# A change to a kernel

A Trainium2 kernel in raw Bass. Each change is traced through the code before it is run; then its result is given, and at the end why.

## The inputs

From the reference program:

~~~python
D_MODEL = 1024
BATCH = 1
SEQ = 512
DEPTH = 2
DEC_BATCH = 8
DEC_SEQ = 4
PAST_LEN = 4096
PAGE_SIZE = 128
N_EVEN = (DEPTH + 1) // 2
N_ODD = DEPTH // 2
ALPHA = (2 * DEPTH) ** 0.25
BETA = (8 * DEPTH) ** -0.25
LN_EPS = 1e-5
A_HEADS = 8
A_HD = 64
A_W = A_HEADS * A_HD
LORA_W = 64
LORA_A = 64
LORA_G = 128
RWKV_SIZES = (A_W, A_W, A_W, LORA_W, LORA_A, LORA_G)
RWKV_COLS = sum(RWKV_SIZES)
GN_EPS = 64e-5
B_HEADS = 8
QK_NOPE = 64
QK_ROPE = 32
V_HD = 64
Q_LORA = 384
KV_LORA = 256
MLA_SIZES = (Q_LORA, KV_LORA, QK_ROPE)
MLA_COLS = sum(MLA_SIZES)
IN_E = RWKV_COLS + MLA_COLS
MIX_E = A_W + B_HEADS * V_HD
SM_SCALE = (QK_NOPE + QK_ROPE) ** -0.5
ROPE_BASE = 10000.0
Q_BLOCK = 128
C_HEADS = 8
C_DK = 64
C_DV = 128
MIX_O = C_HEADS * C_DV
MLSTM_SIZES = (C_HEADS * C_DK, C_HEADS * C_DK, MIX_O, MIX_O, C_HEADS, C_HEADS)
IN_O = sum(MLSTM_SIZES)
MLSTM_CHUNK = 64
GATE_CAP = 15.0
N_KEYS = 128
N_EXPERTS = N_KEYS * N_KEYS
PEER_HEADS = 8
PEER_QDIM = 256
PEER_TOPK = 16
~~~

The reference program's inputs, by name, type and shape:

~~~text
x_prompt: float32 [1, 512, 1024]
x_sample: float32 [8, 4, 1024]
cache_ckv: float32 [1, 320, 128, 256]
cache_kpe: float32 [1, 320, 128, 32]
page_table: int32 [8, 32]
state_shift: float32 [1, 8, 1024]
state_wkv: float32 [1, 8, 8, 64, 64]
state_mlstm_c: float32 [1, 8, 8, 128, 64]
state_mlstm_n: float32 [1, 8, 8, 64]
state_mlstm_m: float32 [1, 8, 8]
w_in_e: float32 [1, 1024, 2464]
mu_e: float32 [1, 1792]
w0_e: float32 [1, 512]
w2_e: float32 [1, 64, 512]
a0_e: float32 [1, 512]
a2_e: float32 [1, 64, 512]
g2_e: float32 [1, 128, 512]
kk_e: float32 [1, 512]
ka_e: float32 [1, 512]
rk_e: float32 [1, 8, 64]
lnx_w_e: float32 [1, 512]
lnx_b_e: float32 [1, 512]
q_norm_e: float32 [1, 384]
w_uq_e: float32 [1, 384, 768]
kv_norm_e: float32 [1, 256]
w_uk_e: float32 [1, 256, 8, 64]
w_uv_e: float32 [1, 256, 8, 64]
w_out_e: float32 [1, 1024, 1024]
w_in_o: float32 [1, 1024, 3088]
b_i_o: float32 [1, 8]
b_f_o: float32 [1, 8]
mh_norm_o: float32 [1, 1024]
w_out_o: float32 [1, 1024, 1024]
peer_wq: float32 [2, 1024, 2048]
peer_k1: float32 [2, 128, 128]
peer_k2: float32 [2, 128, 128]
peer_u: float32 [2, 16384, 1024]
peer_v: float32 [2, 16384, 1024]
ln1_g: float32 [2, 1024]
ln1_b: float32 [2, 1024]
ln2_g: float32 [2, 1024]
ln2_b: float32 [2, 1024]
~~~

## The kernel

This version passes the check below. Parts that the changes do not touch are left out, as marked.

~~~python
from contextlib import ExitStack, contextmanager
import numpy as np
import concourse.bass as bass
from concourse import mybir
ALU = mybir.AluOpType
ACT = mybir.ActivationFunctionType
F32 = mybir.dt.float32
U32 = mybir.dt.uint32
AX = mybir.AxisListType.X
P = 128
D = 1024
KD = D // P
SEQ = 512
NB = 8
NS = 4
TILES = SEQ // P + 1
SAMP = TILES - 1
SEG = 16
NSEG = P // SEG
TOK = SEQ + NB * NS
H = 8
HD = 64
AW = H * HD
PAIRS = H // 2
RW = 3 * AW + 64 + 64 + 128
QL, KV, RP = 384, 256, 32
INE = RW + QL + KV + RP
DV = 128
INO = 2 * AW + 2 * H * DV + 2 * H
NPAGE, PAGE = 32, 128
# ... lines 31 to 35 left out
PH, PK = 8, 16
HK = PH * PK
CAP = 15.0
def constants():
# ... lines 40 to 42 left out
    real = (r % SEG >= 1) & (r % SEG <= NS)
# ... lines 44 to 46 left out
    before, upto = same & (row < col), same & (row <= col)
    same64 = row // 64 == col // 64
    c["mr"] = np.concatenate([before, same64 & (row <= col)], 1)
    c["kr"] = np.concatenate([same64 & (row < col), same64 & (row <= col)], 1)
    c["mks"] = np.concatenate([before, upto], 1)
    c["after16"] = same & (row > col)
    c["off64"] = same64 & (row // SEG > col // SEG)
    c["after64"] = same64 & (row > col)
    c["pair"] = row // HD == col // HD
    c["fold"] = row % HD == np.arange(HD)[None, :]
    c["half_of_row"] = row // 64 == np.arange(2)[None, :]
# ... lines 58 to 65 stand in the diff
    c["causal_s"] = np.where(same & (col <= row) & real[None, :], 0.0, NEG)
    c["last"] = (row == P - 1) & (col >= 0)
    c["last_s"] = row == SEG * (col // SEG) + NS
    c["newest"] = (row == SEG * np.arange(NSEG)[None, :] + NS)
    c["causal"] = np.where(col <= row, 0.0, NEG)
    pos = np.concatenate([np.arange(SEQ), PAST + np.arange(P) % SEG - 1.0])
    inv = (np.float32(10000.0) ** (-np.arange(0, RP, 2, dtype=np.float32) / np.float32(RP))).astype(np.float32)
    ang = pos.astype(np.float32)[:, None] * inv[None, :]
    lay = lambda a: a.reshape(TILES, P, RP // 2).transpose(1, 0, 2).reshape(P, -1)
    c["cos"], c["sin"] = lay(np.cos(ang)), lay(np.sin(ang))
    q = r % NS
    s = np.arange(SEG)
    c["newmask"] = np.where((s[None, :] >= 1) & (s[None, :] <= q[:, None] + 1), 0.0, NEG)
    return {k: np.ascontiguousarray(v, dtype=np.float32) for k, v in c.items()}
CONST_COLS = {k: v.shape[1] for k, v in constants().items()}
CONST_AT, _n = {}, 0
for _k, _w in CONST_COLS.items():
    CONST_AT[_k] = _n
    _n += _w
SETS = {"base": ("ident", "iota"), "rwkv": ("mr", "real"), "mla": ("causal", "newmask"), "mlstm": ("seg_of_row", "causal")}
# ... lines 86 to 91 stand in the diff
    def sb(self, name, shape, dt=F32):
        return self.ctx.enter_context(self.nc.sbuf_tensor(f"{self.name}_{name}", shape, dt))
    def banks(self, name, n=1):
        return self.ctx.enter_context(self.nc.psum_tensor(f"{self.name}_{name}", [P, n, 512], F32))
    def sem(self, name):
        s = self.nc.alloc_semaphore(f"{self.name}_{name}")
        self.sems.append(s)
        return s
# ... lines 100 to 107 left out
class Chain:
    def __init__(self, eng, sem):
        self.eng, self.sem, self.n, self.at = eng, sem, 0, {}
    def __call__(self, ins):
        self.n += 1
        ins.then_inc(self.sem, 1)
        self.eng.wait_ge(self.sem, self.n)
    def tag(self, name, ins):
        self.n += 1
        ins.then_inc(self.sem, 1)
        self.at[name] = self.n
    def need(self, name):
        self.eng.wait_ge(self.sem, self.at[name])
def mid(ap, n):
    return ap.unsqueeze(1).to_broadcast([ap.shape[0], n, ap.shape[1]])
def last(ap, n):
    return ap.unsqueeze(2).to_broadcast([ap.shape[0], ap.shape[1], n])
def project(nc, name, w_dram, n_cols, xT, out):
    chunks = [(a, min(512, n_cols - a)) for a in range(0, n_cols, 512)]
    with Stage(nc, name) as st:
        w = st.sb("w", [P, 2, KD, 512])
        acc = st.banks("acc", 4)
        w_in = [st.sem(f"w_loaded{i}") for i in range(2)]
        tile_done = st.sem("tile_multiplied")
        kept = [st.sem("kept_by_vector"), st.sem("kept_by_scalar")]
        wv = w_dram.rearrange("(k p) n -> p k n", p=P)
        with nc.Block() as block:
            @block.sync
            def _(sp):
                for n, (a, m) in enumerate(chunks):
                    if n >= 2:
                        sp.wait_ge(tile_done, TILES * (n - 1))
                    sp.dma_start(w[:, n % 2, :, 0:m], wv[:, :, a:a + m]).then_inc(w_in[n % 2], 16)
            @block.tensor
            def _(pe):
                for n, (a, m) in enumerate(chunks):
                    pe.wait_ge(w_in[n % 2], 16 * (n // 2 + 1))
                    for t in range(TILES):
                        i = n * TILES + t
                        if i >= 4:
                            pe.wait_ge(kept[i % 2], (i - 4) // 2 + 1)
                        for k in range(KD):
                            mm = nc.tensor.matmul(acc[:, i % 4, 0:m], xT[:, k, t * P:(t + 1) * P],
                                                  w[:, n % 2, k, 0:m], start=k == 0, stop=k == KD - 1)
                        mm.then_inc(tile_done, 1)
            def keep(eng, copy, par):
                for n, (a, m) in enumerate(chunks):
                    for t in range(TILES):
                        i = n * TILES + t
                        if i % 2 == par:
                            eng.wait_ge(tile_done, i + 1)
                            copy(out[:, t, a:a + m], acc[:, i % 4, 0:m]).then_inc(kept[par], 1)
            @block.vector
            def _(dve):
                keep(dve, nc.vector.tensor_copy, 0)
# ... lines 163 to 171 stand in the diff
            a = arena[:, used[0]:used[0] + n]
            used[0] += n
            return a
        prev = part(RW)
        row = {n: part(RW if n == "mu" else AW) for n in ("mu", "w0", "a0", "kk", "ka", "rk")}
        z_s, logd, kk, kp, tmp, e_in, e_neg, kt = (part(AW) for _ in range(8))
        states = arena[:, 0:4096].rearrange("p (b q x) -> p b q x", b=NB, q=PAIRS)
        PTs = arena[:, 4096:6144].rearrange("p (a c x) -> p a c x", a=2, c=NSEG)
        bexp = [arena[:, 6144 + i * 2048:7168 + i * 2048].rearrange("p (c x) -> p c x", c=NSEG) for i in range(2)]
        kexp = [arena[:, 7168 + i * 2048:8192 + i * 2048].rearrange("p (c x) -> p c x", c=NSEG) for i in range(2)]
        row |= {n: sb("row_" + n, [P, AW]) for n in ("lnw", "lnb")}
        wa2, g2 = sb("wa2", [P, AW]), sb("g2", [P, AW])
        lwaT, lgT = sb("lwaT", [P, P]), sb("lgT", [P, P])
        a_s, g_s, e_ex = sb("a", [P, AW]), sb("g", [P, AW]), sb("e_ex", [P, AW])
        e_rev, kend = sb("e_rev", [P, 2, AW]), sb("kend", [P, 2, AW])
        e_chunk = sb("e_chunk", [P, PAIRS * NSEG])
# ... lines 188 to 204 stand in the diff
        rows_in, prev_in, s_in = sem("rows_loaded"), sem("previous_rows"), sem("sample_states_loaded")
        prev_zero, last_in, out_s = sem("previous_zeroed"), sem("last_rows_stored"), sem("states_stored")
        mixed, lora_t, lora_in, lora_out = sem("tokens_shifted"), sem("lora_transposed"), sem("lora_inputs"), sem("lora_products")
        gates_z, gates, sq_sum, root = sem("gate_sums"), sem("gates_ready"), sem("square_sums"), sem("key_norms")
# ... lines 209 to 215 left out
        nt_mm, nt_kept, x_mm, x_kept, h_mm, h_kept = both("block_products"), both("block_products_kept"), both("solutions"), both("solutions_kept"), both("horner"), both("horner_kept")
        g_mm, g_kept, p_mm, p_kept, d_ok = sem("output_maps"), sem("output_maps_kept"), sem("transitions"), sem("transitions_kept"), sem("chunk_decays")
        s_mm, s_kept, y_mm, y_read = sem("states"), sem("states_kept"), sem("outputs"), sem("outputs_read")
        sq_ok, var_ok, dev_ok, bonus, out_ok = sem("squares_of_outputs"), sem("variances"), sem("deviations"), sem("bonus_ready"), sem("tile_done")
        p_zero, s_zero, expd, gexp, ps_kept = sem("transitions_zeroed"), sem("state_zeroed"), sem("keys_spread"), sem("queries_spread"), sem("sample_transitions_kept")
# ... lines 221 to 235 stand in the diff
                for n, src in (("lnw", A["lnx_w_e"]), ("lnb", A["lnx_b_e"])):
                    sp.dma_start(row[n][:, :], src.partition_broadcast(P)).then_inc(rows_in, 16)
# ... lines 238 to 244 stand in the diff
                    sp.dma_start(prev[0:1, :], A["last_rows"][:, t - 1, :]).then_inc(prev_in, 16)
                sp.wait_ge(mixed, TILES)
                sp.wait_ge(gates_z, 2 * TILES)
                sp.dma_start(states[:, :, :, :], A["wkv_s"].rearrange("b q p i -> p b q i")).then_inc(s_in, 16)
                sp.wait_ge(s_kept, 2 * SAMP)
                sp.dma_start(O["wkv_p"].rearrange("q p i -> p q i"), S[:, 2 * SAMP % 3, :, :]).then_inc(out_s, 16)
                for q in range(PAIRS):
# ... lines 252 to 262 stand in the diff
                    turn_(bank[:, 0, P:2 * P], proj[:, t, 3 * AW + P:RW], C["ident"]).then_inc(lora_t, 1)
                def lora_products(t):
                    pe.wait_ge(lora_in, 3 * (t + 1))
                    mmul(bank[:, 1, :], lwaT[0:64, :], wa2[0:64, :], start=True, stop=True)
# ... lines 267 to 289 left out
                half = lambda g: slice(g * HD, (g + 1) * HD)
# ... lines 291 to 369 left out
                def solutions(t, g):
# ... lines 371 to 376 left out
                    mm.then_inc(x_mm[g], 1)
# ... lines 378 to 435 left out
                def sample_pair(q):
# ... lines 437 to 446 left out
                    o = [bank[:, 2 + 2 * (q % 2) + c // 4, c % 4 * P:(c % 4 + 1) * P] for c in range(NSEG)]
                    for c in range(NSEG):
# ... lines 449 to 451 left out
                    pe.wait_ge(gexp, q + 1)
                    for c in range(NSEG):
                        mm = mmul(bank[:, 6, q * P:(q + 1) * P], qexp[q % 2][:, c, :], states[:, c, q, :], start=False, stop=q == PAIRS - 1 and c == NSEG - 1)
                    mm.then_inc(y_mm, 1)
                    pe.wait_ge(ps_kept, 2 * (q + 1))
# ... lines 457 to 467 stand in the diff
                    key_gram(t, 0)
                    key_gram(t, 1)
                    query_grams(t, 1)
                    squares(t, 0)
# ... lines 472 to 523 left out
            def _(act):
                a_, cp = nc.scalar.activation, nc.scalar.copy
                def lora_inputs(t):
                    act.wait_ge(lora_t, t + 1)
                    a_(lwaT[0:64, :], bank[0:64, 0, 0:P], ACT.Tanh).then_inc(lora_in, 1)
                    cp(lwaT[64:P, :], bank[64:P, 0, 0:P]).then_inc(lora_in, 1)
                    a_(lgT[:, :], bank[:, 0, P:2 * P], ACT.Sigmoid).then_inc(lora_in, 1)
                def gate_values(t):
                    act.wait_ge(lora_out, t + 1)
                    act.wait_ge(bonus, t)
                    cp(g_s[:, :], bank[:, 0, :]).then_inc(gates, 1)
# ... lines 535 to 541 left out
                def decay_exps(t):
                    act.wait_ge(sums, t + 1)
                    act.wait_ge(d_ok, t)
# ... lines 545 to 547 left out
                    a_(e_chunk[:, 0:n], bank[:, 0, 0:n], ACT.Exp).then_inc(exps, 1)
# ... lines 549 to 551 left out
                    a_(at, bank[:, 2, :], ACT.Exp).then_inc(exps, 1)
                    act.wait_ge(rev_sum, t + 1)
                    a_(e_rev[:, t % 2, :], bank[:, 0, :], ACT.Exp).then_inc(exps, 1)
                def keep_turned(t, which):
                    for i in which:
                        act.wait_ge(turned, 4 * t + i + 1)
                        src = bank[:, (2, 0, 1, 2)[i], :].rearrange("p (q x) -> p q x", q=PAIRS)
                        cp((arT[:, t % 2, :, 0, :], btT[:, :, :], ktT[:, :, :], arT[:, t % 2, :, 1, :])[i], src).then_inc(turned_kept, 1)
                def squares(t, g):
                    for i, x in enumerate((E_, F_)):
                        act.wait_ge(m2_mm[g], 2 * t + i + 1)
                        cp(flat3(x[:, g, :, :]), bank[:, ((6, 7), (3, 6))[g][i], :]).then_inc(m2_kept[g], 1)
                def fourths(t, g):
                    act.wait_ge(m4_mm[g], 2 * t + 1)
                    cp(flat3(M_[:, g, :, :]), bank[:, (4, 7)[g], :]).then_inc(m4_kept[g], 1)
                    act.wait_ge(m4_mm[g], 2 * t + 2)
                    act.wait_ge(one_m[g], t + 1)
                    cp(MR[g][:, :, 0, :], q4((5, 3)[g])).then_inc(m4_kept[g], 1)
                def eighths(t, g):
                    act.wait_ge(m8_mm[g], t + 1)
                    cp(flat3(E_[:, g, :, :]), bank[:, (5, 7)[g], :]).then_inc(m8_kept[g], 1)
                def block_products(t, g):
                    act.wait_ge(nt_mm[g], t + 1)
                    cp(flat3(F_[:, g, :, :]), bank[:, (5, 7)[g], :]).then_inc(nt_kept[g], 1)
                def solutions(t, g):
                    act.wait_ge(x_mm[g], t + 1)
                    cp(KR[g][:, :, 0, :], q4((6, 3)[g])).then_inc(x_kept[g], 1)
                def output_square(t):
                    act.wait_ge(y_read, t + 1)
                    a_(y2[:, :], yc[:, :], ACT.Square).then_inc(sq_ok, 1)
# ... lines 582 to 592 stand in the diff
                    if t:
                        output_square(t - 1)
                    squares(t, 1)
                    if t:
# ... lines 597 to 602 stand in the diff
                    eighths(t, 1)
                    if ahead:
                        gate_values(t + 1)
                    if t < SAMP:
                        block_products(t, 0)
                        solutions(t, 0)
                        block_products(t, 1)
                        solutions(t, 1)
                        key_norm(t + 1)
                        decay_exps(t + 1)
# ... lines 613 to 627 stand in the diff
                        G.tensor_tensor(TT[:, g, :, :], MR[g][:, :, 0, :], mid(C["ident"], PAIRS), ALU.add).then_inc(one_m[g], 1)
                    if t < SAMP:
# ... lines 630 to 636 stand in the diff
                    pch(G.tensor_tensor(h3(yb[:, :]), h3(val(t)), last(rk_sum[:, t % 2, :], HD), ALU.mult))
                    G.tensor_tensor(ya[:, :], g_s[:, :], row["lnw"][:, :], ALU.mult)
                    pch(G.tensor_tensor(yb[:, :], yb[:, :], row["lnb"][:, :], ALU.add))
# ... lines 640 to 645 stand in the diff
                ch = Chain(dve, chain)
# ... lines 647 to 658 stand in the diff
                        ch.need("shift")
                        ch.tag("shift", tt(prev, prev, row["mu"], ALU.mult))
                    else:
                        ch.need("shift")
                        tt(rw, rw, prev, ALU.add).then_inc(mixed, 1)
                rkv = lambda t: [proj[:, t, i * AW:(i + 1) * AW] for i in range(3)]
# ... lines 665 to 722 left out
                def query_masks(t, g):
                    dve.wait_ge(mr_mm[g], t + 1)
                    tt(MR[g][:, :, :, :].rearrange("p q a x -> p q (a x)"), bank[:, 4:6, :].rearrange("p a (q x) -> p (a q) x", q=2),
                       mid(C["mr" if t < SAMP else "mks"], PAIRS), ALU.mult).then_inc(mr_kept[g], 1)
                def key_masks(t, g):
                    dve.wait_ge(m_mm[g], t + 1)
                    tt(M_[:, g, :, :], q4((7, 3)[g]), mid(C["after16"], PAIRS), ALU.mult).then_inc(m_kept[g], 1 if t < SAMP else 2)
                    if t < SAMP:
                        tt(CF[:, g, :, :], q4((7, 3)[g]), mid(C["off64"], PAIRS), ALU.mult).then_inc(m_kept[g], 1)
                def value_masks(t, g):
                    dve.wait_ge(kr_mm[g], t + 1)
                    tt(KR[g][:, :, :, :].rearrange("p q a x -> p q (a x)"), bank[:, 4:6, :].rearrange("p a (q x) -> p (a q) x", q=2),
                       mid(C["kr" if t < SAMP else "mks"], PAIRS), ALU.mult).then_inc(kr_kept[g], 1)
                def right_keys(t):
                    V.tensor_copy(R[:, :, :, 0, :], at.rearrange("p (q g d) -> p g q d", g=2, d=HD)).then_inc(r_at, 1)
                def right_values(t):
                    dve.wait_ge(kv_mm, t + 1)
                    V.tensor_copy(R[:, :, :, 1, :], bank[:, 7, :].rearrange("p (g q d) -> p g q d", g=2, d=HD)).then_inc(r_kv, 1)
                def inverse(t, g, k):
# ... lines 742 to 745 left out
                    tt(flat3(TT[:, g, :, :]), flat3(TT[:, g, :, :]), bank[:, ((3, 4, 3), (6, 6, 4))[g][k], :], ALU.add).then_inc(inv[g], 1)
                def horner(t, g, k):
# ... lines 748 to 750 left out
                    if k < 2:
                        tt(M_[:, g, :, :], KR[g][:, :, 0, :], b, ALU.add).then_inc(h_kept[g], 1)
                    else:
                        for x, at_ in ((Wp, 0), (U0, HD)):
                            tt(x[:, :, g, :], KR[g][:, :, 0, at_:at_ + HD], b[:, :, at_:at_ + HD], ALU.add).then_inc(h_kept[g], 1)
                def sample_solutions(t, g):
                    dve.wait_ge(x_mm[g], t + 1)
                    for x, at_ in ((Wp, 0), (U0, HD)):
                        V.tensor_copy(x[:, :, g, :], q4((6, 3)[g])[:, :, at_:at_ + HD]).then_inc(h_kept[g], 2)
                def output_maps(t):
                    dve.wait_ge(g_mm, t + 1)
                    tt(GT[:, :, :], q4(3), arT[:, t % 2, :, 1, :], ALU.add).then_inc(g_kept, 1)
                def transitions(t, c):
                    if t == 0:
# ... lines 765 to 771 stand in the diff
                    n = 2 * t + c
                    dve.wait_ge(s_mm, n + 1)
                    tt(S[:, (n + 1) % 3, :, :], q4((7, 3)[c]), mid(C["pair"], PAIRS), ALU.mult).then_inc(s_kept, 1)
                def output_mean(t):
# ... lines 776 to 778 left out
                    ch(tsc(yn[:, 0, :], yn[:, 0, :], 1.0 / HD, None, ALU.mult))
                    tt(h3(yc[:, :]), h3(b), last(yn[:, 0, :], HD), ALU.subtract).then_inc(y_read, 1)
                def output_variance(t):
                    dve.wait_ge(sq_ok, t + 1)
                    ch(V.tensor_reduce(yn[:, 2, :], h3(y2[:, :]), AX, ALU.add))
                    tsc(yn[:, 0, :], yn[:, 2, :], 1.0 / HD, 64e-5, ALU.mult, ALU.add).then_inc(var_ok, 1)
                def output_end(t):
                    dve.wait_ge(dev_ok, t + 1)
                    ch(V.reciprocal(yn[:, 2, :], yn[:, 1, :]))
                    dve.wait_ge(y_read, t + 1)
# ... lines 789 to 809 stand in the diff
                    dve.wait_ge(ss_mm, q + 1)
                    b3 = bank[:, 2 + 2 * (q % 2):4 + 2 * (q % 2), :].rearrange("p a (c x) -> p (a c) x", x=P)
                    tt(states[:, :, q, :], b3, mid(C["pair"], NSEG), ALU.mult).then_inc(ss_kept, 1)
                    if q + 2 < PAIRS:
# ... lines 814 to 887 left out
                dve.wait_ge(out_ok, TILES)
def mla(nc, C, A, proj, mix, O):
    QH = 64 + RP
    ROWS = H * NS
    GB = P // ROWS
    JP = 4
# ... lines 894 to 897 left out
    KR = KV + RP
    ORDER = [SAMP] + list(range(SAMP))
    with Stage(nc, "mla") as st:
        sb, sem = st.sb, st.sem
# ... lines 902 to 927 left out
        part, shrink, total = sb("part", [P, 2]), sb("shrink", [P, 2]), sb("total", [P, 2])
        o_s = sb("o", [P, KV])
        oT = sb("oT", [P, 2, H, NB * SEG])
        bank = st.banks("bank", 8)
# ... lines 932 to 963 left out
        def four_pages(engine, n):
            g, j, b = n // (JB * GB), n // GB % JB, n % GB
            at = (GB * g + b) * NPAGE + JP * j
# ... lines 967 to 972 left out
        with nc.Block() as block:
# ... lines 974 to 1128 left out
            def _(act):
                a_, cp = nc.scalar.activation, nc.scalar.copy
# ... lines 1131 to 1148 left out
                for pos, t in enumerate(ORDER):
# ... lines 1150 to 1164 left out
                    if t == SAMP:
                        act.wait_ge(ql, 1)
                        for k in range(3):
                            m = min(QH, KV - k * QH)
                            for i in range(2):
                                src = bank[0:m, 2 + 2 * k + i, :].rearrange("p (h b s) -> p h b s", h=4, s=SEG)[:, :, :, 1:1 + NS]
                                dst = qlT[0:m, k, :].rearrange("p (b h q) -> p h b q", h=H, q=NS)[:, 4 * i:4 * i + 4, :, :]
# ... lines 1172 to 1305 left out
GTS, DTS = (0, 1), (2, 3, 4)
TD = (SEQ // P - len(GTS)) * P + NB * NS
COL = {2: 0, 3: P, 4: 2 * P, 0: TD, 1: TD + P}
ROWS = [P] * SAMP + [NB * NS]
def turn(nc, name, C, x, xT):
    with Stage(nc, name) as st:
        bank = st.banks("bank", 4)
# ... lines 1313 to 1333 left out
    V = nc.vector
# ... lines 1335 to 1340 left out
    V.scalar_tensor_tensor(out=mv[:, 5:6], in0=mv[:, 0:1], scalar=-1.0, in1=mv[:, 4:5], op0=ALU.mult, op1=ALU.mult).then_inc(sem_sum, 1)
# ... lines 1342 to 1349 left out
def out_project(nc, name, C, mixed, w_dram, gain_dram, shift_dram, x):
    with Stage(nc, name) as st:
# ... lines 1352 to 1355 left out
        bank = st.banks("bank", 8)
# ... lines 1357 to 1359 left out
        with nc.Block() as block:
# ... lines 1361 to 1389 left out
            def _(act):
                def keep(t):
                    if t >= 2:
                        act.wait_ge(done, t - 1)
                    for i in range(2):
                        act.wait_ge(turned, 2 * t + i + 1)
                        nc.scalar.copy(mT[:, t % 2, 4 * i:4 * i + 4, :].rearrange("p a b -> p (a b)"), bank[:, (2 * t + i) % 4, :]).then_inc(kept, 1)
# ... lines 1397 to 1412 left out
GI = 4
NGRP = NK // GI
UNITS = NGRP * GI
BLK = 24
# ... lines 1417 to 1431 left out
def gathers_after():
    at = {("rank", c): 2 for c in range(2 * PH)}
# ... lines 1434 to 1439 left out
def dense_queries():
    n = 2 * PH
    items = [("q", n), ("q", n + 1), ("s", n), ("s", n + 1)]
# ... lines 1443 to 1446 left out
FRONT = dense_queries()
def middle():
    items, unit = [], sum(what == "unit" for what, _ in FRONT)
    for n, (before, after) in enumerate(((10, 6), (6, 5), (6, 5))):
# ... lines 1451 to 1460 left out
def peer(nc, layer, C, A, x):
    n = str(layer)
    with nc.sbuf_tensor("region" + n, [P, 10240], F32) as region, nc.sbuf_tensor("y" + n, [P, len(GTS), D], F32) as y:
# ... lines 1464 to 1467 left out
def peer_mix(nc, name, C, x, wq_dram, k1T_dram, k2T_dram, uT_dram, v_dram, u_rows, v_rows, hidden_dram, grids, region, y):
    NQ = 2 * PH
    with Stage(nc, name) as st:
        sb, sem = st.sb, st.sem
        used = [0]
        def part(shape, dt=F32):
# ... lines 1474 to 1499 left out
        xT = sb("xT", [P, KD, TD])
# ... lines 1501 to 1511 left out
        bank = st.banks("bank", 8)
        turned, kept_t = sem("rows_turned"), [sem("columns_kept_by_vector"), sem("columns_kept_by_scalar")]
        k_in, w_in = sem("sub_keys_loaded"), [sem("wq_loaded0"), sem("wq_loaded1")]
        q_ok, q_kept, s_ok, s_kept, s_used = sem("queries"), sem("queries_kept"), sem("scores"), sem("scores_kept"), sem("scores_ranked")
        chain, diff, expd = sem("vector_chain"), sem("gate_logits"), sem("gate_exps")
        out_ok, p_turned, p_kept, p_neg = sem("picks_ready"), sem("picks_turned"), sem("picks_kept"), sem("picks_negated")
# ... lines 1518 to 1528 left out
        with nc.Block() as block:
            @block.sync
            def _(sp):
                sp.dma_start(kT[:, 0, :], k1T_dram).then_inc(k_in, 16)
                sp.dma_start(kT[:, 1, :], k2T_dram).then_inc(k_in, 16)
                wv = wq_dram.rearrange("(k p) n -> p k n", p=P)
# ... lines 1535 to 1696 left out
            def _(act):
                a_, cp = nc.scalar.activation, nc.scalar.copy
# ... lines 1699 to 1708 left out
                def keep_turn(n):
                    t, i = TURNS[n // 2], n % 2
                    act.wait_ge(turned, n + 1)
                    dst = xg if t in GTS else xT
                    at = COL[t] - (TD if t in GTS else 0)
# ... lines 1714 to 1756 left out
                def keep_picks(n):
                    t = DTS[n]
                    at = slice(COL[t], COL[t] + ROWS[t])
# ... lines 1760 to 1818 left out
            def _(dve):
# ... lines 1820 to 1850 left out
                def keep_turn(n):
                    t, i = TURNS[n // 2], n % 2
                    dve.wait_ge(turned, n + 1)
                    dst = xg if t in GTS else xT
                    at = COL[t] - (TD if t in GTS else 0)
# ... lines 1856 to 1861 left out
                def rank(c, tiles):
                    h, half = c // 2 % PH, c % 2
# ... lines 1864 to 1910 left out
                def weigh(g):
# ... lines 1912 to 1914 left out
                    for j in range(GI):
                        w3 = w[:, g % 2, j, :].rearrange("p (b t) -> p b t", t=BLK)
                        at = (g % 2 * GI + j) * BLK
# ... lines 1918 to 1957 left out
        bank = st.banks("bank", 4)
# ... lines 1959 to 2000 left out
def mlstm(nc, C, A, proj, mix, O):
    VA = DV + 1
    PB = 3
    with Stage(nc, "mlstm") as st:
        sb, sem = st.sb, st.sem
# ... lines 2006 to 2023 left out
        bank = st.banks("bank", 8)
# ... lines 2025 to 2035 left out
        with nc.Block() as block:
# ... lines 2037 to 2051 left out
            def _(pe):
                mmul, turn_ = nc.tensor.matmul, nc.tensor.transpose
                for t in range(TILES):
# ... lines 2055 to 2084 left out
                    for h in range(H):
                        p, g = h // 2, h % 2
                        half = slice(g * 64, (g + 1) * 64)
# ... lines 2088 to 2114 left out
            def _(act):
                a_, cp = nc.scalar.activation, nc.scalar.copy
# ... lines 2117 to 2141 left out
            def _(dve):
# ... lines 2143 to 2158 left out
                tsc(lfs[:, SAMP, :], lfs[:, SAMP, :], C["real"], None, ALU.mult).then_inc(lf_ok, 1)
                h3 = lambda x: x.rearrange("p (h d) -> p h d", h=H)
                def begin(t):
# ... lines 2162 to 2165 left out
                    tt(big[:, :, :], mid(C["ident"], H), last(e[:, :], P), ALU.mult).then_inc(diag, 1)
                begin(0)
                for t in range(TILES):
# ... lines 2169 to 2177 left out
                    tt(Em[:, :, :], Em[:, :, :], last(mu_b[:, 0:H], P), ALU.subtract).then_inc(emx, 1)
# ... lines 2179 to 2187 left out
                    stt(h3(qp[:, :]), h3(q), HD ** -0.5, last(ex[:, 0, :], 64), ALU.mult, ALU.mult).then_inc(qp_ok, 1)
# ... lines 2189 to 2197 left out
                    if not one:
                        dve.wait_ge(att_tk, 3 * (t + 1))
                        for p in range(PAIRS):
                            if p:
                                dve.wait_ge(spread_used, p)
                            tt(big[:, :, :], mid(qpT[:, p, :], NSEG), C["seg_of_col"].rearrange("p (c x) -> p c x", x=P), ALU.mult).then_inc(spread, 1)
                        dve.wait_ge(spread_used, PAIRS)
                        tt(dsel[:, :, :], mid(ex[:, 3, :], NB), last(C["newest"], H), ALU.mult).then_inc(dsel_ok, 1)
                        dve.wait_ge(dcol, 1)
                        ch(V.tensor_copy(flat(dec[:, :, :]), bank[:, 3, 0:NB * H]))
                        for p in range(PAIRS):
                            tt(big[:, :, :], mid(kw[:, p * P:(p + 1) * P], NSEG), last(C["seg_of_row"], P), ALU.mult).then_inc(spread, 1)
                            for g in range(2):
                                half = slice(g * 64, (g + 1) * 64)
# ... lines 2212 to 2216 left out
                    else:
                        dve.wait_ge(num, t + 1)
                        dve.wait_ge(stp, t + 1)
                        for h in range(H):
                            p, g = h // 2, h % 2
                            half = slice(g * 64, (g + 1) * 64)
# ... lines 2223 to 2231 left out
                    d4 = den[:, 2, :].rearrange("p (q g) -> p q g", g=2)
# ... lines 2233 to 2245 left out
                    ch(tt(Em[:, :, :], Em[:, :, :], last(ms[:, 0, :], DV), ALU.mult))
                    ch(tt(flat(Em[:, :, :]), flat(Em[:, :, :]), mh[:, :], ALU.mult))
                    dve.wait_ge(sig, t + 1)
                    tt(mix[:, t, :], flat(Em[:, :, :]), proj[:, t, 2 * AW + H * DV:2 * AW + 2 * H * DV], ALU.mult).then_inc(tile_ok, 1)
                    dve.wait_ge(tile_ok, t + 1)
@contextmanager
def consts(nc, name, A, C):
# ... lines 2253 to 2279 stand in the diff
        with nc.sbuf_tensor("mix_o", [P, TILES, D], F32) as mix:
            with consts(nc, "mlstm", A, B) as C, nc.sbuf_tensor("proj_o", [P, TILES, INO], F32) as proj:
                with nc.sbuf_tensor("xT_o", [P, KD, TILES * P], F32) as xT:
                    turn(nc, "turn_o", C, x, xT)
                    project(nc, "in_o", A["w_in_o"], INO, xT, proj)
                mlstm(nc, C, A, proj, mix, O)
            out_project(nc, "out_o", B, lambda t, k: mix[:, t, k * P:(k + 1) * P], A["w_out_o"], A["ln1_g1"], A["ln1_b1"], x)
        peer(nc, 1, B, A, x)
        store(nc, [(O["y"].rearrange("(t p) d -> p t d", p=P), x[:, :, :]),
                   (O["shift"][0:1, :], A["x0"][SEQ - 1:SEQ, :]),
                   (O["shift"][1:1 + NB, :], A["x0"][SEQ:, :].rearrange("(b s) d -> b s d", s=SEG)[:, NS, :])])
def store(nc, pairs):
    with Stage(nc, f"store{nc.next_id()}") as st:
        sent = st.sem("arrays_stored")
        with nc.Block() as block:
            @block.sync
            def _(sp):
                for dst, src in pairs:
                    sp.dma_start(dst, src).then_inc(sent, 16)
                sp.wait_ge(sent, 16 * len(pairs))
def load(nc, pairs):
    with Stage(nc, f"load{nc.next_id()}") as st:
        here = st.sem("arrays_loaded")
        with nc.Block() as block:
            @block.sync
            def _(sp):
                for dst, src in pairs:
                    sp.dma_start(dst, src).then_inc(here, 16)
                sp.wait_ge(here, 16 * len(pairs))
def layouts(i):
# ... lines 2310 to 2313 left out
    x0 = np.concatenate([i["x_prompt"][0], pad.reshape(P, D)], 0)
# ... lines 2315 to 2350 left out
def kernel(**inputs):
# ... lines 2352 to 2355 left out
    A, O, arrays = {}, {}, {}
    for n, v in given.items():
        arrays["in_" + n] = np.ascontiguousarray(v)
        A[n] = nc.dram_tensor("in_" + n, v.shape, mybir.dt.from_np(v.dtype), kind="ExternalInput").ap()
    for n, shape in SCRATCH.items():
        A[n] = nc.dram_tensor("scratch_" + n, shape, F32, kind="Internal").ap()
    for n, shape in OUTPUTS.items():
        O[n] = nc.dram_tensor("out_" + n, shape, F32, kind="ExternalOutput").ap()
# ... lines 2364 to 2383 left out
    return tuple(np.ascontiguousarray(a) for a in out)
~~~

## The check

Each version is built for the chip and then run in the instruction-level simulator with its race detector on. The run must end, and the outputs must be finite and agree with the reference within bounds. A version can fail by a data race, a semaphore race, a deadlock, NaN or inf, wrong values, a read of memory that it has not written, or a refusal by the build. The simulator fills memory that was never written with NaN and refuses most reads of bytes that still belong to an earlier tile. The race detector takes semaphore waits and drains, with what follows from them, as order. Queue order serves between TensorE's matmuls and transposes, except in the row-tile case below; on another engine it does not order a compute instruction's write after an earlier compute instruction's read, whatever the distance. It also counts as data races, when nothing orders them, two engines on one PSUM bank and 32-partition quadrant, reads included; two matmuls from different row tiles of one tiling mode into one bank and quadrant; and two Pool instructions in which different Q7 cores both read or both write the same 16 partitions, the cores being counted from each operand's start partition. A wait on an engine's compute instruction covers its earlier compute instructions. Most reads of SBUF or PSUM bytes last written under another tensor's name are refused, padding included.

## Change 1, to the kernel above

~~~diff
--- before.py
+++ after.py
@@ -58,8 +58,8 @@
     c["negc"] = np.full((P, 1), -np.exp(-0.5))
     c["negc_real"] = real[:, None] * -np.exp(-0.5)
     c["seg_of_row"] = row // SEG == np.arange(NSEG)[None, :]
+    c["real"] = real[:, None]
     c["seg_of_col"] = np.broadcast_to((np.arange(NSEG)[:, None] == r[None, :] // SEG).reshape(1, -1), (P, NSEG * P))
-    c["real"] = real[:, None]
     c["upto16"] = upto
     c["upto"] = row <= col
     c["ones"] = np.ones((P, P))
@@ -86,6 +86,9 @@
 def const_span(name):
     first, end = SETS[name]
     return CONST_AT[first], CONST_AT[end] + CONST_COLS[end]
+def const_views(tile, name):
+    lo, hi = const_span(name)
+    return {k: tile[:, at - lo:at - lo + CONST_COLS[k]] for k, at in CONST_AT.items() if lo <= at < hi}
 class Stage:
     def __init__(self, nc, name):
         self.nc, self.name, self.ctx, self.sems = nc, name, ExitStack(), []
@@ -163,9 +166,17 @@
             @block.scalar
             def _(act):
                 keep(act, nc.scalar.copy, 1)
-def rwkv(nc, C, A, proj, mix, O):
+IN_CHUNKS = [(0, 512), (512, 512), (1024, 512), (1536, 256), (RW, 512), (RW + 512, INE - RW - 512)]
+IN_ITEMS = [(n, t) for n in range(len(IN_CHUNKS)) for t in range(TILES)]
+IN_TAIL = 4 * TILES
+def rwkv(nc, base, A, proj_b, mix, O):
     with Stage(nc, "rwkv") as st:
         sb, sem = st.sb, st.sem
+        flat3 = lambda x: x.rearrange("p a b -> p (a b)")
+        lo, hi = const_span("rwkv")
+        tile = sb("consts", [P, hi - lo])
+        C = const_views(base, "base") | const_views(tile, "rwkv")
+        proj = sb("proj", [P, TILES, RW])
         arena = sb("arena", [P, 10240])
         used = [0]
         def part(n):
@@ -188,17 +199,31 @@
         nrm, yn, rk_sum = sb("nrm", [P, 3, H]), sb("yn", [P, 3, H]), sb("rk_sum", [P, 2, H])
         arT = sb("arT", [P, 2, PAIRS, 2, P])
         btT, ktT = sb("btT", [P, PAIRS, P]), sb("ktT", [P, PAIRS, P])
-        MR, KR = ([sb(f"{n}{g}", [P, PAIRS, 2, P]) for g in range(2)] for n in ("MR", "KR"))
-        M_, CF, TT, E_, F_ = (sb(n, [P, 2, PAIRS, P]) for n in ("M", "CF", "TT", "E", "F"))
-        qexp = [x[:, :, :, :].rearrange("p a b c -> p (a b) c") for x in (CF, E_)]
-        R = sb("R", [P, 2, PAIRS, 2, HD])
-        Wp, U0 = sb("Wp", [P, PAIRS, 2, HD]), sb("U0", [P, PAIRS, 2, HD])
-        GT = sb("GT", [P, PAIRS, P])
-        PT = sb("PT", [P, 2, PAIRS, P])
-        dchunk = sb("dchunk", [P, 2, AW])
-        S = sb("S", [P, 3, PAIRS, P])
+        solve = sb("solve", [P, 14336])
+        taken = [0]
+        def piece(*shape):
+            n = int(np.prod(shape))
+            a = solve[:, taken[0]:taken[0] + n]
+            taken[0] += n
+            names = " ".join("abcd"[:len(shape)])
+            return a.rearrange(f"p ({names}) -> p {names}", **dict(zip("abcd", shape)))
+        xT = piece(KD, TILES * P)
+        w_in_ring = piece(2, KD, 512)
+        taken[0] = 0
+        CF, E_, TT, M_, F_ = (piece(2, PAIRS, P) for _ in range(5))
+        MR, KR = ([piece(PAIRS, 2, P) for _ in range(2)] for _ in range(2))
+        R = piece(2, PAIRS, 2, HD)
+        Wp, U0 = piece(PAIRS, 2, HD), piece(PAIRS, 2, HD)
+        GT = piece(PAIRS, P)
+        PT = piece(2, PAIRS, P)
+        S = piece(3, PAIRS, P)
+        spare = solve[:, 0:2304].rearrange("p (a x) -> p a x", a=2)
+        qexp = [spare[:, i, 0:NSEG * P].rearrange("p (c x) -> p c x", c=NSEG) for i in range(2)]
+        qdiag = [spare[:, i, :].rearrange("p (c y) -> p c y", y=P + SEG)[:, :, 0:SEG] for i in range(2)]
+        dchunk = sb("dchunk", [P, AW])
+        dsamp = [dchunk[:, :], flat3(F_[:, 0, :, :])]
         yc, y2 = sb("yc", [P, AW]), sb("y2", [P, AW])
-        ya, yb = sb("ya", [P, AW]), sb("yb", [P, AW])
+        ya, yb, ymix = sb("ya", [P, AW]), sb("yb", [P, AW]), sb("ymix", [P, AW])
         bank = st.banks("bank", 8)
         at, bt, rt = e_ex[:, :], e_neg, e_in
         both = lambda name: [sem(name + "_even"), sem(name + "_odd")]
@@ -221,15 +246,39 @@
         ps_mm, ss_mm, ss_kept = sem("sample_transitions"), sem("sample_states"), sem("sample_states_kept")
         scaled_end = sem("end_operands")
         chain, pchain = sem("vector_chain"), sem("pool_chain")
+        const_in, x_in, w_in = sem("constants_loaded"), sem("x_loaded"), [sem("w_loaded0"), sem("w_loaded1")]
+        in_mm, in_kept = sem("projected"), [sem("projected_kept_by_vector"), sem("projected_kept_by_scalar")]
+        mix_out, q_zero = sem("mixed_stored"), sem("queries_zeroed")
+        keeper = lambda i: 1 if i >= IN_TAIL else i % 2
+        kept_upto = lambda i, e: sum(keeper(j) == e for j in range(i + 1))
+        in_bank = lambda i: 3 + i % 5
+        def keep_projected(eng, copy, e, items):
+            for i in items:
+                if keeper(i) == e:
+                    n, t = IN_ITEMS[i]
+                    a, m = IN_CHUNKS[n]
+                    eng.wait_ge(in_mm, i + 1)
+                    dst = proj[:, t, a:a + m] if a < RW else proj_b[:, t, a - RW:a - RW + m]
+                    copy(dst, bank[:, in_bank(i), 0:m]).then_inc(in_kept[e], 1)
         hd = lambda x, q, g: x[:, (2 * q + g) * HD:(2 * q + g + 1) * HD]
         val = lambda t: proj[:, t, 2 * AW:3 * AW]
         q4 = lambda b: bank[:, b, :].rearrange("p (q x) -> p q x", q=PAIRS)
-        flat3 = lambda x: x.rearrange("p a b -> p (a b)")
         with nc.Block() as block:
             @block.sync
             def _(sp):
-                sp.dma_start(prev[1:P, :], proj[0:P - 1, 0, 0:RW]).then_inc(prev_in, 16)
-                sp.dma_start(A["last_rows"], proj[P - 1:P, 0:SAMP, 0:RW]).then_inc(last_in, 16)
+                xv, wv = A["xT0"].rearrange("(k p) t -> p k t", p=P), A["w_in_e"].rearrange("(k p) n -> p k n", p=P)
+                def load_w(n):
+                    a, m = IN_CHUNKS[n]
+                    if n >= 2:
+                        sp.wait_ge(in_mm, TILES * (n - 1))
+                    sp.dma_start(w_in_ring[:, n % 2, :, 0:m], wv[:, :, a:a + m]).then_inc(w_in[n % 2], 16)
+                for k in range(0, KD, 2):
+                    sp.dma_start(xT[:, k:k + 2, :], xv[:, k:k + 2, :]).then_inc(x_in, 16)
+                    sp.dma_start(w_in_ring[:, 0, k:k + 2, :], wv[:, k:k + 2, 0:512]).then_inc(w_in[0], 16)
+                load_w(1)
+                blo, bhi = const_span("base")
+                sp.dma_start(base[:, :], A["consts"][:, blo:bhi]).then_inc(const_in, 16)
+                sp.dma_start(tile[:, :], A["consts"][:, lo:hi]).then_inc(const_in, 16)
                 for n, src in (("mu", A["mu_e"]), ("w0", A["w0_e"]), ("a0", A["a0_e"]), ("kk", A["kk_e"]),
                                ("ka", A["ka_e"]), ("rk", A["rk_e"])):
                     sp.dma_start(row[n], src.partition_broadcast(P)).then_inc(rows_in, 16)
@@ -238,7 +287,17 @@
                 sp.dma_start(wa2[0:64, :], A["w2_e"]).then_inc(rows_in, 16)
                 sp.dma_start(wa2[64:128, :], A["a2_e"]).then_inc(rows_in, 16)
                 sp.dma_start(g2[:, :], A["g2_e"]).then_inc(rows_in, 16)
-                sp.wait_ge(last_in, 16)
+                for n in range(2, len(IN_CHUNKS)):
+                    load_w(n)
+                    if n == 4:
+                        for e in range(2):
+                            sp.wait_ge(in_kept[e], kept_upto(3 * TILES, e))
+                        sp.dma_start(prev[1:P, :], proj[0:P - 1, 0, 0:RW]).then_inc(prev_in, 16)
+                        sp.dma_start(A["last_rows"][:, 0, :], proj[P - 1:P, 0, 0:RW]).then_inc(last_in, 16)
+                for e in range(2):
+                    sp.wait_ge(in_kept[e], kept_upto(IN_TAIL - 1, e))
+                sp.dma_start(A["last_rows"][:, 1:SAMP, :], proj[P - 1:P, 1:SAMP, 0:RW]).then_inc(last_in, 16)
+                sp.wait_ge(last_in, 32)
                 for t in range(1, TILES):
                     sp.wait_ge(mixed, t)
                     sp.dma_start(prev[1:P, :], proj[0:P - 1, t, 0:RW]).then_inc(prev_in, 16)
@@ -252,11 +311,28 @@
                     sp.wait_ge(ss_kept, q + 1)
                     sp.dma_start(O["wkv_s"][q].rearrange("b p i -> p b i"), states[:, :, q, :]).then_inc(out_s, 16)
                 sp.wait_ge(out_s, 16 * (1 + PAIRS))
+                sp.wait_ge(mix_out, 16 * TILES)
             @block.tensor
             def _(pe):
                 mmul, turn_ = nc.tensor.matmul, nc.tensor.transpose
-                pe.wait_ge(rows_in, 16 * 11)
+                def project(i):
+                    n, t = IN_ITEMS[i]
+                    m = IN_CHUNKS[n][1]
+                    if n and t == 0:
+                        pe.wait_ge(w_in[n % 2], 16 * (n // 2 + (1 if n % 2 else KD // 2)))
+                    if i >= 5:
+                        e = keeper(i - 5)
+                        pe.wait_ge(in_kept[e], kept_upto(i - 5, e))
+                    for k in range(KD):
+                        if i == 0 and k % 2 == 0:
+                            pe.wait_ge(x_in, 16 * (k // 2 + 1))
+                            pe.wait_ge(w_in[0], 16 * (k // 2 + 1))
+                        mm = mmul(bank[:, in_bank(i), 0:m], xT[:, k, t * P:(t + 1) * P], w_in_ring[:, n % 2, k, 0:m], start=k == 0, stop=k == KD - 1)
+                    mm.then_inc(in_mm, 1)
                 def lora_turns(t):
+                    if t == 0:
+                        pe.wait_ge(rows_in, 16 * 11)
+                        pe.wait_ge(const_in, 32)
                     pe.wait_ge(mixed, t + 1)
                     pe.wait_ge(turned_kept, 4 * t)
                     turn_(bank[:, 0, 0:P], proj[:, t, 3 * AW:3 * AW + P], C["ident"])
@@ -457,11 +533,22 @@
                     for c in range(NSEG):
                         mm = mmul(o[c], PTs[:, q % 2, c, :], states[:, c, q, :], start=False, stop=c % 4 == 3)
                     mm.then_inc(ss_mm, 1)
+                for i in range(IN_TAIL + 1):
+                    project(i)
                 lora_turns(0)
+                project(IN_TAIL + 1)
                 lora_products(0)
+                project(IN_TAIL + 2)
                 decay_sums(0)
+                project(IN_TAIL + 3)
                 reverse_sums(0)
+                project(IN_TAIL + 4)
+                project(IN_TAIL + 5)
                 operand_turns(0, range(4))
+                for i in range(IN_TAIL + 6, len(IN_ITEMS)):
+                    project(i)
+                for e in range(2):
+                    pe.wait_ge(in_kept[e], kept_upto(len(IN_ITEMS) - 1, e))
                 for t in range(TILES):
                     ahead = t + 1 < TILES
                     query_grams(t, 0)
@@ -582,11 +669,20 @@
                 def output_root(t):
                     act.wait_ge(var_ok, t + 1)
                     a_(yn[:, 1, :], yn[:, 0, :], ACT.Sqrt).then_inc(dev_ok, 1)
+                def store_mixed(t):
+                    act.wait_ge(out_ok, t + 1)
+                    act.dma_start(mix[t * P:(t + 1) * P, :], ymix[:, :]).then_inc(mix_out, 16)
+                keep = lambda *items: keep_projected(act, cp, 1, items)
+                keep(*range(IN_TAIL + 1))
                 lora_inputs(0)
+                keep(IN_TAIL + 1)
                 gate_values(0)
                 key_norm(0)
+                keep(IN_TAIL + 2)
                 decay_exps(0)
+                keep(IN_TAIL + 3, IN_TAIL + 4, IN_TAIL + 5)
                 keep_turned(0, range(4))
+                keep(*range(IN_TAIL + 6, len(IN_ITEMS)))
                 for t in range(TILES):
                     ahead = t + 1 < TILES
                     squares(t, 0)
@@ -597,6 +693,8 @@
                         output_root(t - 1)
                     fourths(t, 0)
                     fourths(t, 1)
+                    if t:
+                        store_mixed(t - 1)
                     if ahead:
                         lora_inputs(t + 1)
                     eighths(t, 0)
@@ -613,15 +711,18 @@
                         keep_turned(t + 1, range(4))
                 output_square(SAMP)
                 output_root(SAMP)
+                store_mixed(SAMP)
             @block.gpsimd
             def _(pool):
                 G = nc.gpsimd
                 G.memset(prev[0:1, :], 0.0).then_inc(prev_zero, 1)
+                pool.wait_ge(in_mm, len(IN_ITEMS))
                 G.memset(PT[:, :, :, :], 0.0).then_inc(p_zero, 1)
                 G.memset(S[:, 0, :, :], 0.0).then_inc(s_zero, 1)
                 pch = Chain(pool, pchain)
                 h3 = lambda x: x.rearrange("p (h d) -> p h d", h=H)
                 pool.wait_ge(rows_in, 16 * 11)
+                pool.wait_ge(const_in, 32)
                 for t in range(TILES):
                     for g in range(2):
                         pool.wait_ge(mr_kept[g], t + 1)
@@ -630,7 +731,7 @@
                         pool.wait_ge(exps, 5 * t + 1)
                         if t:
                             pool.wait_ge(p_kept, 4 * t)
-                        G.tensor_tensor(dchunk[:, 0, :].rearrange("p (c x) -> p c x", x=HD), mid(C["fold"], 2 * PAIRS), last(e_chunk[:, 0:2 * PAIRS], HD), ALU.mult).then_inc(d_ok, 1)
+                        G.tensor_tensor(dchunk[:, :].rearrange("p (c x) -> p c x", x=HD), mid(C["fold"], 2 * PAIRS), last(e_chunk[:, 0:2 * PAIRS], HD), ALU.mult).then_inc(d_ok, 1)
                     pool.wait_ge(out_ok, t)
                     pool.wait_ge(gates, 3 * t + 1)
                     pool.wait_ge(rk_ok, t + 1)
@@ -640,6 +741,9 @@
                     G.tensor_tensor(yb[:, :], yb[:, :], g_s[:, :], ALU.mult).then_inc(bonus, 1)
                 pool.wait_ge(rk_ok, TILES)
                 G.memset(PTs, 0.0).then_inc(p_zero, 1)
+                for g in range(2):
+                    pool.wait_ge(x_mm[g], TILES)
+                G.memset(spare, 0.0).then_inc(q_zero, 1)
             @block.vector
             def _(dve):
                 V = nc.vector
@@ -647,12 +751,14 @@
                 tt, stt, tsc = V.tensor_tensor, V.scalar_tensor_tensor, V.tensor_scalar
                 h3 = lambda x: x.rearrange("p (h d) -> p h d", h=H)
                 half = lambda g: slice(g * HD, (g + 1) * HD)
+                keep_projected(dve, V.tensor_copy, 0, range(IN_TAIL))
                 dve.wait_ge(rows_in, 16 * 11)
+                dve.wait_ge(const_in, 32)
                 dve.wait_ge(prev_zero, 1)
                 def shift_rows(t, k):
                     rw = proj[:, t, 0:RW]
                     if k == 0:
-                        dve.wait_ge(last_in, 16)
+                        dve.wait_ge(last_in, 32 if t else 16)
                         dve.wait_ge(prev_in, 16 * (2 * t + 1))
                         ch.tag("shift", tt(prev, prev, rw, ALU.subtract))
                     elif k == 1:
@@ -765,7 +871,7 @@
                         dve.wait_ge(p_zero, 1)
                     dve.wait_ge(p_mm, 2 * t + c + 1)
                     dve.wait_ge(d_ok, t + 1)
-                    d4 = dchunk[:, 0, :].rearrange("p (q c x) -> p q c x", c=2, x=HD)
+                    d4 = dchunk[:, :].rearrange("p (q c x) -> p q c x", c=2, x=HD)
                     for g in range(2):
                         tt(PT[half(g), c, :, half(g)], q4(4 + c)[half(g), :, half(g)], d4[half(g), :, c, :], ALU.add).then_inc(p_kept, 1)
                 def state(t, c):
@@ -789,21 +895,23 @@
                     ch(tt(h3(yc[:, :]), h3(yc[:, :]), last(yn[:, 2, :], HD), ALU.mult))
                     dve.wait_ge(bonus, t + 1)
                     ch(tt(yc[:, :], yc[:, :], ya[:, :], ALU.mult))
-                    tt(mix[:, t, 0:AW], yc[:, :], yb[:, :], ALU.add).then_inc(out_ok, 1)
+                    dve.wait_ge(mix_out, 16 * t)
+                    tt(ymix[:, :], yc[:, :], yb[:, :], ALU.add).then_inc(out_ok, 1)
                 def spread_keys(q):
                     for x, y in ((bexp, e_rev), (kexp, kend)):
                         tt(x[q % 2], mid(y[:, SAMP % 2, q * P:(q + 1) * P], NSEG), last(C["seg_of_row"], P), ALU.mult).then_inc(expd, 1)
                 def spread_queries(q):
                     dve.wait_ge(g_kept, TILES)
-                    tt(qexp[q % 2], mid(GT[:, q, :], NSEG), C["seg_of_col"].rearrange("p (c x) -> p c x", x=P), ALU.mult).then_inc(gexp, 1)
+                    dve.wait_ge(q_zero, 1)
+                    V.tensor_copy(qdiag[q % 2], GT[:, q, :].rearrange("p (c x) -> p c x", x=SEG)).then_inc(gexp, 1)
                 def sample_decays(q):
-                    ch.tag(f"decay{q % 2}", tt(dchunk[:, q % 2, :].rearrange("p (c x) -> p c x", x=HD), mid(C["fold"], NSEG),
+                    ch.tag(f"decay{q % 2}", tt(dsamp[q % 2].rearrange("p (c x) -> p c x", x=HD), mid(C["fold"], NSEG),
                                                last(e_chunk[:, q * NSEG:(q + 1) * NSEG], HD), ALU.mult))
                 def sample_pair(q):
                     dve.wait_ge(ps_mm, q + 1)
                     dve.wait_ge(p_zero, 2)
                     ch.need(f"decay{q % 2}")
-                    d3 = dchunk[:, q % 2, :].rearrange("p (c x) -> p c x", x=HD)
+                    d3 = dsamp[q % 2].rearrange("p (c x) -> p c x", x=HD)
                     for g in range(2):
                         b3 = bank[half(g), 0:2, :].rearrange("p a (c x) -> p (a c) x", x=P)
                         tt(PTs[half(g), q % 2, :, half(g)], b3[:, :, half(g)], d3[half(g), :, :], ALU.add).then_inc(ps_kept, 1)
@@ -2253,27 +2361,23 @@
     lo, hi = const_span(name)
     with nc.sbuf_tensor(f"const_{name}", [P, hi - lo], F32) as tile:
         load(nc, [(tile[:, :], A["consts"][:, lo:hi])])
-        yield C | {k: tile[:, at - lo:at - lo + CONST_COLS[k]] for k, at in CONST_AT.items() if lo <= at < hi}
+        yield C | const_views(tile, name)
 def build(nc, A, O):
-    def in_part(part, lo, hi, proj):
-        with nc.sbuf_tensor(f"xT_e{part}", [P, KD, TILES * P], F32) as xT:
-            load(nc, [(xT[:, :, :], A["xT0"].rearrange("(k p) t -> p k t", p=P))])
-            project(nc, f"in_e{part}", A["w_in_e"][:, lo:hi], hi - lo, xT, proj)
     with ExitStack() as ctx:
-        B = ctx.enter_context(consts(nc, "base", A, {}))
-        with nc.sbuf_tensor("mix_a", [P, TILES, AW], F32) as mix_a:
-            with consts(nc, "rwkv", A, B) as C, nc.sbuf_tensor("proj_e0", [P, TILES, RW], F32) as proj:
-                in_part(0, 0, RW, proj)
-                rwkv(nc, C, A, proj, mix_a, O)
-            with nc.sbuf_tensor("mix_b", [P, TILES, AW], F32) as mix_b:
-                with consts(nc, "mla", A, B) as C, nc.sbuf_tensor("proj_e1", [P, TILES, INE - RW], F32) as proj:
-                    in_part(1, RW, INE, proj)
+        lo, hi = const_span("base")
+        base = ctx.enter_context(nc.sbuf_tensor("const_base", [P, hi - lo], F32))
+        B = const_views(base, "base")
+        mixed_a = nc.dram_tensor("scratch_mixed_a", (TILES * P, AW), F32, kind="Internal").ap()
+        with nc.sbuf_tensor("mix_b", [P, TILES, AW], F32) as mix_b:
+            with nc.sbuf_tensor("proj_e1", [P, TILES, INE - RW], F32) as proj:
+                rwkv(nc, base, A, proj, mixed_a, O)
+                with consts(nc, "mla", A, B) as C:
                     mla(nc, C, A, proj, mix_b, O)
-                with nc.sbuf_tensor("x_e", [P, TILES, D], F32) as x:
-                    load(nc, [(x[:, :, :], A["x0"].rearrange("(t p) d -> p t d", p=P))])
-                    half = lambda t, k: (mix_a if k < 4 else mix_b)[:, t, k % 4 * P:(k % 4 + 1) * P]
-                    out_project(nc, "out_e", B, half, A["w_out_e"], A["ln1_g0"], A["ln1_b0"], x)
-                    store(nc, [(A["x_mid"].rearrange("(t p) d -> p t d", p=P), x[:, :, :])])
+            with nc.sbuf_tensor("x_e", [P, TILES, D], F32) as x, nc.sbuf_tensor("mix_a", [P, TILES, AW], F32) as mix_a:
+                load(nc, [(x[:, :, :], A["x0"].rearrange("(t p) d -> p t d", p=P)), (mix_a[:, :, :], mixed_a.rearrange("(t p) d -> p t d", p=P))])
+                half = lambda t, k: (mix_a if k < 4 else mix_b)[:, t, k % 4 * P:(k % 4 + 1) * P]
+                out_project(nc, "out_e", B, half, A["w_out_e"], A["ln1_g0"], A["ln1_b0"], x)
+                store(nc, [(A["x_mid"].rearrange("(t p) d -> p t d", p=P), x[:, :, :])])
         x = ctx.enter_context(nc.sbuf_tensor("x", [P, TILES, D], F32))
         load(nc, [(x[:, :, :], A["x_mid"].rearrange("(t p) d -> p t d", p=P))])
         peer(nc, 0, B, A, x)
~~~

### Trace

1. The diff, hunk by hunk.
 - `real` moves before `seg_of_col`, so the "rwkv" span loses `seg_of_col`.
 - `const_views` is factored out.
 - `IN_CHUNKS`, `IN_ITEMS`, `IN_TAIL` appear. `rwkv` now owns its constants, `proj` and `arena`.
 - `solve` [P, 14336] carries `xT` and `w_in_ring`, then the solver matrices, `spare`, `qdiag`, `dsamp[1]`. `ymix` is new.
 - New semaphores: `const_in`, `x_in`, `w_in[2]`, `in_mm`, `in_kept[2]`, `mix_out`, `q_zero`.
 - SP: interleaved x and w loads, `load_w`, split `last_rows` stores, final `mix_out` wait.
 - PE: `project(i)` woven through the prologue, banks 3 to 7.
 - ACT: `keep` calls and `store_mixed`.
 - Pool: new waits and the memset of `spare`.
 - DVE: `keep_projected`, `last_in` 32 or 16, `ymix`, `qdiag`, `dsamp`.
 - `build`: `mixed_a` in DRAM, reordered tensors.

2. Constants. Are spans whole? "rwkv" still runs from `mr` to `real`, and the only printed rwkv user of `seg_of_col`, `spread_queries`, is rewritten. "mlstm" spans `seg_of_row` to `causal`, so it holds both. Closed.

3. Solve layout. `xT` is 8*640 = 5120 columns and the ring is 2*8*512 = 8192, ending at 13312. The second layout: five pieces to 5120, MR to 7168, KR to 9216, R to 10240, Wp and U0 to 11264, GT to 11776, PT to 12800, S to 14336. That equals the allocation. Six chunks of five tiles make 30 items. The last chunk has INE-RW-512 = 672-512 = 160 columns.

4. Weight counts. Slot 0 gets four quarters and then n=2: the wait is 16*(1+4) = 80 and five DMAs give 80. For n=4 it is 96, six DMAs. Slot 1: n=1 waits 16, n=3 waits 32, n=5 waits 48. `load_w(2)` waits for `in_mm` 5, after which slot 0 is free. Totals agree.

5. The first item. SP issues, with no wait between them, four `xT` DMAs on `x_in` and four quarter loads on `w_in[0]`. PE at i=0 executes `pe.wait_ge(x_in, 16 * (k // 2 + 1))` and the same on `w_in[0]`, so at k=0 it asks for 16, at k=2 for 32, at k=4 for 48. Does `x_in` >= 16 prove that `xT[:, 0:2]` has landed? Four DMAs of 128 partitions each post up to sixteen separate +1 writes. The Trainium skill (DMA: Bandwidth & Descriptors) states that when DMAs in flight share one semaphore, a wait for an intermediate multiple can pass before the earlier DMA has landed, because the later one's engine completions fill the count. It also says completion is not FIFO per issuing engine. Engine 0 may post for pairs 0 and 1 before engine 15 posts for pair 0. The value 16 can thus be met by different increments, and the matmul for k=0 may read partitions not yet written. No other wait covers it: for n=0 the `n and t == 0` branch is skipped. The wait at k=6 asks for 64, the complete total, and is sound, but it comes after the matmuls for k=0 to 5.

6. Does another place have the same shape? `last_in`: the tile 0 store is issued at n==4, the other after `in_kept` for item 19. SP does not wait for the first before issuing the second. DVE waits `32 if t else 16` after its own keeps, so both may be in flight. Sixteen mixed increments could pass before the tile 0 row is read, and `tt(rw, rw, prev, ALU.add)` then overwrites it. This is a second intermediate wait.

7. The other new DMA counts. `const_in` is awaited at 32, its full total. `rows_in` is awaited at 16*11, the full total. `prev_in` at t=0 has one DMA, and later ones need `mixed`. `mix_out`: DVE waits 16*t before it writes `ymix` for tile t, and the store t needs `out_ok` t+1, so one is in flight at a time. These hold.

8. Deadlock? `project(20)` needs item 15 kept, which is DVE's (15 is odd, so ACT keeper 1). Correction: it is ACT's, and ACT runs `keep(*range(IN_TAIL + 1))` first. `lora_turns(0)` needs `mixed` 1, which needs `prev_in` 16. SP issues that after `in_mm` 15 and items up to 15 kept. `load_w(5)` needs `in_mm` 20, which PE reaches before `lora_turns(0)`. No cycle appears in the printed lines.

9. Solver pieces over the ring. Pool waits for `in_mm` 30 before PT and S are cleared. `right_keys` writes R (columns 9216 to 10240, ring slot 1) with no wait of its own. Chunk 5 reads slot 1 in items 25 to 29. The DVE call order is left out, so nothing is concluded.

10. Sample phase. `spare` is 2*1152 = 2304 columns. The stride of 144 with 16 kept places block c at 128c+16c, the diagonal. The memset of `spare` waits for both `x_mm` at TILES, and `spread_queries` waits for `q_zero`. `dsamp[1]` sits in F_ at 4096, outside `spare`. Left-out PE reads of TT near the end cannot be traced. `mixed_a` is read only after SP's wait for `mix_out` 80.

11. Forecast. The intermediate waits on `x_in` and `w_in[0]` come at the first matmul, on every schedule, and can be met by increments of different DMAs. This is expected to be reported as a semaphore race, ahead of the `last_in` case and the open R question. The remaining doubt is whether DMAs from one queue are taken as completing in order.

Verdict before the run: it fails with a semaphore race (chance of passing: 32 in 100).

### Result

The version failed with a semaphore race.

~~~text
SemaphoreRace: PE (I-120) waits for semaphore $193 rwkv_x_loaded >= 16, which can be met by SP (I-52) (incremented it to 16) and also by SP (I-58) (incremented it to 64): on hardware the wait may pass after either.
~~~

## Trying a fix

Step 5 found it: PE I-120 wants `rwkv_x_loaded` >= 16, yet SP I-52 and I-58 both feed $193, up to 64. Each pair needs its own count, `w_in[0]`'s quarters included. Step 6's `last_in` has the same slip; SP must await the first store.

~~~diff
--- before.py
+++ after.py
@@ -247,5 +247,5 @@
         scaled_end = sem("end_operands")
         chain, pchain = sem("vector_chain"), sem("pool_chain")
-        const_in, x_in, w_in = sem("constants_loaded"), sem("x_loaded"), [sem("w_loaded0"), sem("w_loaded1")]
+        const_in, x_in, w_in = sem("constants_loaded"), [sem(f"first_loaded{i}") for i in range(KD // 2)], [sem("w_loaded0"), sem("w_loaded1")]
         in_mm, in_kept = sem("projected"), [sem("projected_kept_by_vector"), sem("projected_kept_by_scalar")]
         mix_out, q_zero = sem("mixed_stored"), sem("queries_zeroed")
@@ -274,6 +274,6 @@
                     sp.dma_start(w_in_ring[:, n % 2, :, 0:m], wv[:, :, a:a + m]).then_inc(w_in[n % 2], 16)
                 for k in range(0, KD, 2):
-                    sp.dma_start(xT[:, k:k + 2, :], xv[:, k:k + 2, :]).then_inc(x_in, 16)
-                    sp.dma_start(w_in_ring[:, 0, k:k + 2, :], wv[:, k:k + 2, 0:512]).then_inc(w_in[0], 16)
+                    sp.dma_start(xT[:, k:k + 2, :], xv[:, k:k + 2, :]).then_inc(x_in[k // 2], 16)
+                    sp.dma_start(w_in_ring[:, 0, k:k + 2, :], wv[:, k:k + 2, 0:512]).then_inc(x_in[k // 2], 16)
                 load_w(1)
                 blo, bhi = const_span("base")
@@ -297,4 +297,5 @@
                 for e in range(2):
                     sp.wait_ge(in_kept[e], kept_upto(IN_TAIL - 1, e))
+                sp.wait_ge(last_in, 16)
                 sp.dma_start(A["last_rows"][:, 1:SAMP, :], proj[P - 1:P, 1:SAMP, 0:RW]).then_inc(last_in, 16)
                 sp.wait_ge(last_in, 32)
@@ -320,5 +321,5 @@
                     m = IN_CHUNKS[n][1]
                     if n and t == 0:
-                        pe.wait_ge(w_in[n % 2], 16 * (n // 2 + (1 if n % 2 else KD // 2)))
+                        pe.wait_ge(w_in[n % 2], 16 * ((n + 1) // 2))
                     if i >= 5:
                         e = keeper(i - 5)
@@ -326,6 +327,5 @@
                     for k in range(KD):
                         if i == 0 and k % 2 == 0:
-                            pe.wait_ge(x_in, 16 * (k // 2 + 1))
-                            pe.wait_ge(w_in[0], 16 * (k // 2 + 1))
+                            pe.wait_ge(x_in[k // 2], 32)
                         mm = mmul(bank[:, in_bank(i), 0:m], xT[:, k, t * P:(t + 1) * P], w_in_ring[:, n % 2, k, 0:m], start=k == 0, stop=k == KD - 1)
                     mm.then_inc(in_mm, 1)
~~~

Each first-chunk semaphore receives 32 in all, and PE asks for 32. Slot 0 then counts only chunks 2 and 4, at 16 and 32; slot 1 keeps 16, 32 and 48. The second `last_in` increment follows the first. Three more semaphores are allocated, and no SBUF is added. The new SP wait closes no cycle. The main risk is a hidden fault, above all R over ring slot 1, whose DVE call order is left out. Chance of passing: 77 in 100.

The patched version passed the check.

The run confirms that one semaphore per quarter pair, awaited at its total of 32, removes the reported race; the patched version was not run on a chip. The patch cures the fault and keeps the early start of the first matmuls. It gives up the overlap of the two `last_rows` stores: SP now waits for the first before it issues the second. That hunk was not run alone, so no run shows that it is needed. The printed waits do: without it, the second store's increments are ordered neither after DVE's wait for 16 nor after the first store's increments.

## Why change 1 failed

The deciding rule is in the Trainium skill (DMA: Bandwidth & Descriptors): DMAs in flight on one semaphore mix their per-engine increments, and one queue does not complete in FIFO order, so a count proves landing only where every increment that it does not count is ordered after the wait or after the counted increments.

A chip would be harmed: by that page, matmuls for k=0 to 5 could read rows that have not landed. Before the change, `load` awaited the full total for `xT`, and `project` had one DMA in flight per `w_in` semaphore.

The trace in hindsight. Step 5 decided it, by the right cause. The totals of steps 3, 4 and 7 that bear on it hold on a recount. Step 8 corrects its own keeper for item 15. Step 1 is wrong to list `arena` among what `rwkv` newly owns: its line is unchanged context in the diff. Nothing rests on that.

The result settles step 11's doubt for this wait: the checker does not take the increments of these DMAs, though of one queue, as landing in order. Step 6's second fault, `last_in` awaited at 16 with two stores possibly in flight, is closed in the patched version by SP's wait before the second store; no run reported it by itself. Step 9 left R over ring slot 1 open because the DVE call order is left out. The patched version leaves the printed R lines unchanged and passed, so no race was found there in the simulator, and the ordering line stays unseen. Step 10 also left TT reads open.

To carry over. When one load is split into several DMAs so that compute can start early, check each wait against the increments that it does not count: each must be ordered after the wait or after the increments that it counts. A staircase of 16, 32, 48 on one semaphore, with the DMAs in flight together, does not show which piece has landed, even from one queue. DVE's wait for 16 on `last_in` is sound in the patched version, because the second store is issued only after the first has landed.
